# A change to a kernel

A Trainium2 kernel in raw Bass. Each change is traced through the code before it is run; then its result is given, and at the end why.

## The inputs

From the reference program:

~~~python
D_MODEL = 1024
BATCH = 1
SEQ = 512
DEPTH = 2
GRID_W = 64
CTX_LEN = 256
N_EVEN = (DEPTH + 1) // 2
N_ODD = DEPTH // 2
RMS_EPS = 1e-6
POOL_WIDTH = D_MODEL // 2
POOL_WINDOWS = (2, 4, 8, 16)
POOL_GROUP = POOL_WIDTH // len(POOL_WINDOWS)
HG_WIDTH = D_MODEL // 2
HG_HEAD_DIM = 128
HG_HEADS = HG_WIDTH // HG_HEAD_DIM
HG_CHUNK = 64
AB_IN = POOL_WIDTH + 5 * HG_WIDTH
AB_MIX = POOL_WIDTH + HG_WIDTH
ATT_HEAD_DIM = 128
ATT_HEADS = D_MODEL // ATT_HEAD_DIM
ATT_KV_HEADS = 2
ATT_GROUP = ATT_HEADS // ATT_KV_HEADS
ATT_IN = (ATT_HEADS + 2 * ATT_KV_HEADS) * ATT_HEAD_DIM
Q_BLOCK = 128
ROPE_THETA = 10000.0
FFN_HIDDEN = ((8 * D_MODEL + 3 * 256 - 1) // (3 * 256)) * 256
F32 = jnp.float32
N_A_LAYERS = DEPTH // 2
N_B_LAYERS = DEPTH - N_A_LAYERS
GATED_NORM_EPS = 1e-5
SSM_EXPAND = 2
SSM_D_INNER = SSM_EXPAND * D_MODEL
SSM_HEAD_DIM = 64
SSM_N_HEADS = SSM_D_INNER // SSM_HEAD_DIM
SSM_N_GROUPS = 8
SSM_D_STATE = 128
SSM_CONV = 4
SSM_CHUNK = 128
FFN_DIM = 2816
def setup_inputs(seed=0):
    out = dict(first_inputs(seed))
    for name, value in second_inputs(seed + 1).items():
        if name != "x":
            out[name + "_2"] = value
    return out
def setup_inputs(seed=0):
    import zlib
    import numpy as np
    out = dict(_drawn_inputs(seed))
    spreads = {}
    factors = {'norm_g': 2.796,
     'hg_lower': 8.0,
     'hg_onorm_g': 8.0,
     'att_qnorm_g': 8.0,
     'att_knorm_g': 8.0,
     'a_norm_2': 4.427,
     'ssm_conv_b_2': 4.906,
     'ssm_d_2': 200.0,
     'ssm_norm_2': 6.759,
     'kv_norm_2': 8.0,
     'b_norm_2': 8.0,
     'ffn_norm_2': 6.104}
    for name, (base, spread) in spreads.items():
        noise = np.random.default_rng([zlib.crc32(name.encode()), seed]).standard_normal(out[name].shape)
        drawn = base * np.exp(spread * noise) if base else spread * noise
        out[name] = __import__('jax').numpy.asarray(drawn.astype(out[name].dtype))
    for name, factor in factors.items():
        out[name] = (out[name] * factor).astype(out[name].dtype)
    return out
~~~

## The kernel

This version passes the check below. Parts that the changes do not touch are left out, as marked.

~~~python
import numpy as np
import concourse.bass as bass
from concourse import mybir
from contextlib import ExitStack
P = 128
D = 1024
ND = D // P
TL, TC = 512, 256
TA = TL + TC
HID = 2816
NH = HID // P
EPS = 1e-6
GEPS = 1e-5
RAW, SPL = 4, 2
KC = 11
NBANK = 4
# ... lines 17 to 22 left out
NSH = 32
# ... lines 24 to 41 left out
LN_EXP = "natural_log_exp_and_others"
def upto(taken, n, seed=0):
    return taken[0], taken[1] + n + seed
class Counts:
    def __init__(self, make):
        self.make, self.sems, self.at = make, {}, {}
# ... lines 48 to 53 left out
def build(nc, xT, ctxT, cvec, vecs, cst, ada0, ada1, w_ab_in, w_ab_out, w_pool, w_f0u, w_f0d, w_att_in, w_att_out,
# ... lines 55 to 58 left out
    with ctx:
# ... lines 60 to 69 left out
        K = 1024
# ... lines 71 to 77 left out
        w_hi = [seq(f"w_hi{i}", [P, KC, P], f32r) for i in range(SPL)]
        w_lo = [seq(f"w_lo{i}", [P, KC, P], f32r) for i in range(SPL)]
        x = seq("x", [P, ND, TL])
        vec = seq("vec", [P, NVEC])
        ones = seq("ones", [P, P])
        ident = seq("ident", [P, P])
        ssd_mask = seq("ssd_mask", [P, P])
        mods = [seq(f"mods{l}", [P, 2, 48]) for l in range(2)]
        gains = [seq(f"gains{l}", [P, 2, 4, ND]) for l in range(2)]
        epsv = seq("epsv", [P, 4])
        small = seq("small", [P, 64])
        rstd = seq("rstd", [P, TL])
        o_xc = o
        xc = seq("xc", [P, ND, TC])
        A0 = o
        two = [ctx.enter_context(nc.psum_tensor(f"two{i}", [P, 1024], f32)) for i in range(4)]
        ps = [two[i // 2][:, 512 * (i % 2):512 * (i % 2) + 512] for i in range(8)]
# ... lines 95 to 100 left out
        def arena(name, shape, off, dt=f32):
            return at(name, shape, A0 + off, dt)
        h_hi = arena("h_hi", [P, ND, TL], 0, f32r)
        h_lo = arena("h_lo", [P, ND, TL], 16 * K, f32r)
        y = arena("y", [P, ND, TL], 0)
        hid_hi = arena("hid_hi", [P, NH, TL], 32 * K, f32r)
        hid_lo = arena("hid_lo", [P, NH, TL], 76 * K, f32r)
        hidc_hi = arena("hidc_hi", [P, NH, TC], 32 * K, f32r)
        hidc_lo = arena("hidc_lo", [P, NH, TC], 54 * K, f32r)
        wk = [arena(f"wk{i}", [P, TL], 120 * K + 2 * K * i) for i in range(4)]
        c_hi = arena("c_hi", [P, ND, TC], 32 * K, f32r)
        c_lo = arena("c_lo", [P, ND, TC], 40 * K, f32r)
        cnt = Counts(lambda n: ctx.enter_context(nc.semaphore(n)))
        raw_ready = [cnt.take(f"raw_ready{i}", 0)[0] for i in range(RAW)]
        split_done = cnt.take("split_done", 0)[0]
        hi_done = cnt.take("hi_done", 0)[0]
        chunk_done = cnt.take("chunk_done", 0)[0]
        mm_free = cnt.take("mm_free", 0)[0]
# ... lines 119 to 124 left out
        def astep(ins):
            steps["act"] += 1
            ins.then_inc(act_step, 1)
            nc.scalar.wait_ge(act_step, steps["act"])
# ... lines 129 to 133 left out
        def sig(eng, ins, taken, n=1):
            sent[taken] = sent.get(taken, 0) + n
            ins.then_inc(taken[0], n)
            eng.wait_ge(*upto(taken, sent[taken]))
        progress = {"chunk": 0, "tile": 0, "phase_in": 0}
        phases = []
        class Phase:
            def __init__(self):
                phases.append(self)
            def sp(self, sp): pass
            def pool(self, pool): pass
            def act(self, act): pass
            def dve(self, dve): pass
            def pe(self, pe): pass
# ... lines 148 to 157 stand in the diff
                self.table, self.hi_act = table, hi_act
                self.chunk0, self.tile0 = progress["chunk"], progress["tile"]
                progress["chunk"] += tiles * parts
# ... lines 161 to 174 left out
            def sp(self, sp):
                def turn(i, a):
                    for j in range(RAW):
                        sp.wait_ge(split_done, self.chunk0 + RAW * i + j + 1)
                        src = self.w[bass.ds(RAW * i + j, 1)].rearrange("o p k f -> (o p) k f")
# ... lines 180 to 185 stand in the diff
                    for j in range(RAW):
                        s = j % SPL
                        c = self.chunk0 // RAW
# ... lines 189 to 195 stand in the diff
                                                w_hi[s][:, 0:self.kt].bitcast(f32), ALU.subtract).then_inc(split_done, 1)
                self.loops(pool, turn)
            def pe(self, pe):
                pe.wait_ge(mm_free, self.tile0 + NBANK)
# ... lines 200 to 215 left out
                def turn(i, a):
# ... lines 217 to 219 left out
                    for n in range(SPL if head else 0, self.per):
# ... lines 221 to 223 left out
                        for part in range(self.parts):
# ... lines 225 to 227 left out
                            for rhs, dst in ((self.rhs, ps[bank][:, 0:self.t]),) + (
                                    ((self.ctx_rhs, self.ctx_out(n)),) if both else ()):
                                for k in range(self.kt):
                                    kk = part * self.kt + k
                                    hi, lo = rhs(kk)
                                    nc.tensor.matmul(dst, w_hi[s][:, k], hi, start=kk == 0, stop=False)
                                    nc.tensor.matmul(dst, w_hi[s][:, k], lo, start=False, stop=False)
# ... lines 235 to 248 stand in the diff
                nc.scalar.copy(w_hi[j % SPL][:, 0:self.kt], w_raw[j][:, 0:self.kt]).then_inc(hi_done, 1)
            def after_chunk(self, act, i, j):
                act.wait_ge(chunk_done, SPL + self.chunk0 + RAW * i + j + 1)
                if j + SPL < RAW:
                    self.round_hi(act, i, j + SPL)
# ... lines 254 to 259 stand in the diff
                    self.loops(dve, lambda i, a: self.rows.dve(dve, i, a))
            def tile(self, i, n):
# ... lines 262 to 264 left out
            def out(self, n):
                return ps[self.bank(n)][:, 0:self.t]
            def ctx_out(self, n):
                return ps[4 + n][:, 0:TC]
            @property
# ... lines 270 to 277 stand in the diff
                progress["chunk"] += ND * parts
                progress["tile"] += ND
            def place(self, c):
                g, r = divmod(c, 4 * self.parts)
                part, t = divmod(r, 4)
                return 4 * g + t, part
            def tile_done(self, t):
                g, r = divmod(t, 4)
                return (chunk_done, SPL + self.chunk0 + 4 * self.parts * g + 4 * (self.parts - 1) + r + 1)
# ... lines 287 to 293 stand in the diff
                    n = self.chunk0 + c
                    sp.wait_ge(split_done, n + 1)
                    src = self.w[self.parts * t + part:self.parts * t + part + 1].rearrange("o p k f -> (o p) k f")
                    sp.dma_start(w_raw[n % RAW][:, 0:self.kt], src).then_inc(raw_ready[n % RAW], 16)
            def pool(self, pool):
                for c in range(ND * self.parts):
                    n = self.chunk0 + c
                    raw, hi, lo = w_raw[n % RAW][:, 0:self.kt], w_hi[n % SPL][:, 0:self.kt], w_lo[n % SPL][:, 0:self.kt]
                    pool.wait_ge(raw_ready[n % RAW], 16 * (n // RAW + 1))
                    pool.wait_ge(chunk_done, n + 1)
                    nc.gpsimd.tensor_scalar(hi, raw, 1.0, 1.0, ALU.mult, ALU.mult).then_inc(hi_done, 1)
                    pool.wait_ge(hi_done, n + 1)
                    nc.gpsimd.tensor_tensor(lo, raw, hi.bitcast(f32), ALU.subtract).then_inc(split_done, 1)
            def pe(self, pe):
                if self.gate:
                    pe.wait_ge(*self.gate)
                ended = 0
# ... lines 311 to 318 stand in the diff
                    for k in range(self.kt):
                        kk = part * self.kt + k
                        hi, lo = self.rhs(kk)
                        if self.k_gate and t == 0:
                            pe.wait_ge(*self.k_gate(kk))
                        nc.tensor.matmul(self.out(t), w_hi[n % SPL][:, k], hi, start=kk == 0, stop=False)
# ... lines 325 to 344 stand in the diff
                self.sq_ready, self.sq_summed = cnt.take("sq_ready", ND), cnt.take("sq_summed", ND)
                self.rstd_ready = cnt.take("rstd_ready", 1)
                self.done = upto(self.rstd_ready, 1)
            def dve(self, g, dve, t):
                dve.wait_ge(*g.tile_done(t))
                nc.vector.tensor_tensor(x[:, t], x[:, t], g.out(t), ALU.add).then_inc(mm_free, 1)
# ... lines 351 to 355 left out
            def pe(self, pe, t):
                pe.wait_ge(*upto(self.sq_ready, t + 1))
                nc.tensor.matmul(ps[6][:], ones[:], wk[2 + t % 2][:], start=t == 0, stop=t == ND - 1).then_inc(self.sq_summed[0], 1)
            def pe_end(self, pe): pass
            def dve_end(self, dve): pass
# ... lines 361 to 365 left out
        class NormAddTail:
# ... lines 367 to 372 left out
            def act(self, g, act, t):
# ... lines 374 to 377 left out
                nc.scalar.copy(y[:, t], g.out(t)).then_inc(mm_free, 1)
            def pe(self, pe, t):
                pe.wait_ge(*upto(self.sq_ready, t + 1))
                nc.tensor.matmul(ps[6][:], ones[:], wk[2 + t % 2][:], start=t == 0, stop=t == ND - 1).then_inc(self.sq_summed[0], 1)
            def act_end(self, act):
                nc.scalar.preload_act_table_set(LN_EXP)
# ... lines 384 to 389 stand in the diff
                        act.wait_ge(*upto(self.sq_summed, ND + k - 1))
                    nc.scalar.activation(wk[2 + k % 2][:], x[:, k], ACT.Square, scale=1.0 / 32).then_inc(self.sq_ready[0], 1)
                act.wait_ge(*upto(self.sq_summed, 2 * ND))
                astep(nc.scalar.activation(rstd[:], ps[6][:], ACT.Ln, bias=epsv[:, 0:1]))
                sig(nc.scalar, nc.scalar.activation(rstd[:], rstd[:], ACT.Exp, scale=-0.5), self.rstd_ready)
            def pe_end(self, pe):
# ... lines 396 to 401 stand in the diff
                for k in range(ND + 1):
                    if k < ND:
                        nc.vector.scalar_tensor_tensor(wk[k % 2][:], y[:, k], self.gain(k), rstd[:], ALU.mult, ALU.mult).then_inc(self.scaled[0], 1)
# ... lines 405 to 410 stand in the diff
                self.src, self.nt, self.t, self.count, self.eps, self.gate = src, nt, t, count, eps, gate
# ... lines 412 to 465 left out
            def __init__(self, xt, yt, nt, t, gain, rms, gate=None):
                super().__init__()
                self.x, self.y, self.nt, self.t, self.gain, self.rms, self.gate = xt, yt, nt, t, gain, rms, gate
                self.scaled, self.added = cnt.take("y_scaled", nt), cnt.take("x_added", nt)
            def ready(self, k):
                return (self.added[0], self.added[1] + k + 1)
# ... lines 472 to 485 left out
        ada_used = cnt.take("ada_used", 0)[0]
        ada_in = [cnt.take(f"ada_in{i}", 0)[0] for i in range(2)]
        class AdaBufs:
            def __init__(self, name, off):
                self.raw = [arena(f"{name}_raw{i}", [P, D], off + 4 * K * i) for i in range(2)]
                self.c = arena(f"{name}_c", [P, 2, D], off + 8 * K)
                self.junk = [arena(f"{name}_junk{i}", [P, D], off + (16 + 4 * i) * K) for i in range(2)]
        class AdaC(Phase):
            def __init__(self, bufs, gate):
                super().__init__()
                self.bufs, self.gate = bufs, gate
                self.c_in, self.c_ready = cnt.take("c_in", 32), cnt.take("c_ready", 1)
# ... lines 498 to 502 left out
            def act(self, act):
                act.wait_ge(*upto(self.c_in, 32))
                sig(nc.scalar, nc.scalar.activation(self.bufs.c[:, :], self.bufs.c[:, :], ACT.Silu), self.c_ready)
            def dve(self, dve):
                dve.wait_ge(*upto(self.c_ready, 1))
        class AdaRows:
            def __init__(self, w, layer, bufs):
                self.w, self.layer, self.bufs, self.m0 = w, layer, bufs, 48 * layer
            def load(self, sp, n, j):
                sp.wait_ge(ada_used, 2 * (self.m0 + n) + 2)
                sp.dma_start(self.bufs.raw[j][:], self.w[bass.ds(n, 1)].rearrange("o p k -> (o p) k")).then_inc(ada_in[j], 16)
            def chunk(self, dve, n, pairs, j):
                dve.wait_ge(ada_in[j], 16 * (pairs + 1))
                for v in range(2):
                    dve.wait_ge(ada_used, 4 + 2 * (self.m0 + n) + v - 1)
                    nc.vector.scalar_tensor_tensor(self.bufs.junk[v][:], self.bufs.raw[j][:], 1.0, self.bufs.c[:, v], ALU.mult, ALU.mult,
                                                   accum_out=mods[self.layer][:, v, bass.ds(n, 1)]).then_inc(ada_used, 1)
        class AdaTurns:
            def __init__(self, rows, first, per, until):
                self.rows, self.first, self.per, self.until = rows, first, per, until
            def sp(self, sp, i, a, j):
                if a < self.until:
                    for q in range(j * self.per // RAW, (j + 1) * self.per // RAW):
                        self.rows.load(sp, self.first + self.per * i + q, q % 2)
            def dve(self, dve, i, a, part=0, parts=1):
# ... lines 528 to 548 stand in the diff
                self.rows, self.n = rows, n
            def sp(self, sp):
                with sp.Fori(0, self.n // 2) as i:
                    for j in range(2):
                        self.rows.load(sp, 2 * i + j, j)
            def dve(self, dve):
                with dve.Fori(0, self.n // 2) as i:
                    for j in range(2):
                        self.rows.chunk(dve, 2 * i + j, self.rows.m0 // 2 + i, j)
# ... lines 558 to 578 left out
        LAT, CTX = slice(TC, TA), slice(0, TC)
# ... lines 580 to 601 left out
            def __init__(self):
                super().__init__()
                self.val = loaded(2)
                self.diff, self.lb = cnt.take("lb_diff", 1), cnt.take("lb_ready", 1)
# ... lines 606 to 610 left out
            def dve(self, dve):
                sig(nc.vector, nc.vector.tensor_tensor(small[:, 24:32], V("hg_lower", 0, 8), V("hg_lower", 8, 8), ALU.subtract), self.diff)
                dve.wait_ge(self.lb[0], self.lb[1] + 1)
                vstep(nc.vector.tensor_scalar(omlv, lbv, -1.0, 1.0, ALU.mult, ALU.add))
            def act(self, act):
                act.wait_ge(self.diff[0], self.diff[1] + 1)
                sig(nc.scalar, nc.scalar.activation(lbv, small[:, 24:32], ACT.Sigmoid), self.lb)
        class Windows:
            def __init__(self, edges):
                self.edges = edges
                self.ready = cnt.take("pool_y", 4)
# ... lines 622 to 653 left out
        mix_hi = [arena(f"mix_hi{k}", [P, TA], (48 + 3 * (k if k < 4 else 8 + 4 * (k - 4))) * K, f32r) for k in range(8)]
        mix_lo = [arena(f"mix_lo{k}", [P, TA], (48 + 3 * (4 + k if k < 3 else 10 if k == 3 else 9 + 4 * (k - 4))) * K, f32r) for k in range(8)]
        TAIL_POOL = {2: (0, 3), 3: (1,), 4: (2,)}
        class Hgrn(Phase):
# ... lines 658 to 689 left out
            def ready(self, *use):
                return upto(self.in_ps, self.uses.index(use) + 1)
# ... lines 692 to 707 left out
            def sp(self, sp):
                sp.wait_ge(*upto(self.windows.ready, 4))
                sp.dma_start(p_w[:, :, :], w_pool).then_inc(phase_in, 16)
# ... lines 711 to 860 left out
            def dve(self, dve):
# ... lines 862 to 894 left out
                for h in range(HEADS + 1):
# ... lines 896 to 937 left out
                    if t >= 0:
                        dve.wait_ge(*upto(self.mix_hi, t + 1))
                        nc.vector.tensor_tensor(mix_lo[4 + t][:], z[:, 11 + 4 * t], mix_hi[4 + t][:].bitcast(f32), ALU.subtract).then_inc(self.mix_lo[0], 1)
            def prod(self, h, d, l, flat=False):
# ... lines 942 to 949 stand in the diff
                    for j in range(n * g.parts, (n + 1) * g.parts) if g.hi_act else ():
                        g.after_chunk(act, i, j)
                    act.wait_ge(chunk_done, g.tile(i, n))
                    ins = nc.scalar.copy(dst[:, bass.ds(g.per * i + n, 1)].rearrange("p o t -> p (o t)"), g.out(n))
                    if cdst is not None:
                        ins = nc.scalar.copy(cdst[:, bass.ds(g.per * i + n, 1)].rearrange("p o t -> p (o t)"), g.ctx_out(n))
# ... lines 956 to 963 stand in the diff
            def act(self, g, act, i, a):
                for q in range(2):
                    act.wait_ge(chunk_done, g.tile(i, 2 * q))
                    if g.hi_act:
                        g.after_chunk(act, i, 2 * q)
                    nc.scalar.activation(wk[q][:, 0:self.t], g.out(2 * q), ACT.Silu).then_inc(self.silu[0], 1)
                    if g.hi_act:
# ... lines 971 to 976 stand in the diff
                    dve.wait_ge(chunk_done, g.tile(i, 2 * q + 1))
                    dve.wait_ge(self.silu[0], self.silu[1] + 2 * i + q + 1)
                    nc.vector.tensor_tensor(val, wk[q][:, 0:self.t], val, ALU.mult).then_inc(self.gated[0], 1)
# ... lines 980 to 987 stand in the diff
        r_sq = [arena(f"r_sq{i}", [P, TA], (32 + 3 * i) * K) for i in range(2)]
# ... lines 989 to 1159 left out
                        sig(nc.vector, nc.vector.tensor_tensor(self.units[m]["lo"], ps[6 + m % 2][:, 0:P], self.units[m]["hi"].bitcast(f32),
                                                               ALU.subtract), self.att_lo)
# ... lines 1162 to 1188 left out
            def __init__(self):
                self.first, self.tap, self.out = cnt.take("conv_first", 32), cnt.take("conv_tap", 2 * 32), cnt.take("conv_out", 32)
# ... lines 1191 to 1462 left out
            def __init__(self, layer):
                self.layer = layer
                self.first, self.tap = cnt.take("ffn_first", 2 * NH), cnt.take("ffn_tap", 4 * NH)
                self.silu, self.gated, self.hi = cnt.take("ffn_silu", NH), cnt.take("ffn_gated", NH), cnt.take("hid_hi_ready", NH)
# ... lines 1467 to 1501 left out
            def __init__(self):
                super().__init__()
# ... lines 1504 to 1517 left out
            def act(self, act):
                act.sem_inc(mm_free, NBANK)
                act.wait_ge(const_in, 64)
                act.wait_ge(dve_step, 1)
            def pool(self, pool):
                pool.sem_inc(split_done, RAW)
            def pe(self, pe):
                pe.sem_inc(chunk_done, SPL)
                pe.wait_ge(dve_step, 1)
                pe.wait_ge(const_in, 64)
        class Store(Phase):
            def __init__(self, rms):
                super().__init__()
                self.rms, self.scaled = rms, cnt.take("out_scaled", ND)
            def dve(self, dve):
                dve.wait_ge(*self.rms.done)
                for k in range(ND):
                    sig(nc.vector, nc.vector.scalar_tensor_tensor(y[:, k], x[:, k], V("final_norm", k), rstd[:], ALU.mult, ALU.mult), self.scaled)
# ... lines 1536 to 1541 left out
        xt, xct = lambda k: x[:, k], lambda k: xc[:, k]
        yt, yct = lambda k: y[:, k], lambda k: yc[:, k]
        hhi, hlo = lambda k: h_hi[:, k], lambda k: h_lo[:, k]
        hrhs = lambda k: (h_hi[:, k], h_lo[:, k])
        crhs = lambda k: (c_hi[:, k], c_lo[:, k])
        hcrhs = lambda k: (h_hi[:, k, 0:TC], h_lo[:, k, 0:TC])
        always = lambda k: (const_in, 64)
        gain = lambda v, q, l=0: lambda k: gains[l][:, v, q, k:k + 1]
        shift = lambda v, q, l=0: lambda k: mods[l][:, v, 24 * q + k:24 * q + k + 1]
        vgain = lambda name, i=0: lambda k: V(name, i + k)
        same = lambda g: lambda k: g
# ... lines 1553 to 1557 left out
        ada = AdaEnd(0, 0, 16, (0,), (ada_used, 4 + 2 * 16))
# ... lines 1559 to 1564 left out
        turns0 = AdaTurns(rows0, 16, 8, 4)
        gm = Gemm(w_ab_in, 24, 1, 8, hrhs, ctx_rhs=crhs, evac_act=z_evac_act, peel=(1, 2, 3, 4, 5), gate=ap.done, rows=turns0,
# ... lines 1567 to 1600 stand in the diff
        o1_lo = [arena(f"o1_lo{h}", [P, TL], (90 + 2 * h) * K, f32r) for h in range(8)]
        def z1_evac(g, act, i, a):
            for n in range(4):
                act.wait_ge(chunk_done, g.tile(i, n))
                dst = z1[:, bass.ds(4 * i + n, 1)].rearrange("p o t -> p (o t)")
                ins = nc.scalar.copy(dst[:, 0:TL], g.out(n))
                if a == 2:
                    ins = nc.scalar.copy(dst[:, TL:TA], g.ctx_out(n))
# ... lines 1609 to 1613 left out
        gm = Gemm(w_att_in, 12, 1, 8, hrhs, ctx_rhs=crhs, ctx_from=8, evac_act=z1_evac, peel=(2,), gate=ap.done)
# ... lines 1615 to 1622 left out
        gm = OutGemm(w_att_out, 1, 8, lambda k: (o1_hi[k][:], o1_lo[k][:]), r, gate=at_.done)
        ap = Apply(xt, ND, TL, gain(0, 2, 1), shift(0, 1, 1), hhi, hlo, r)
        r = NormAddTail(gain(0, 3, 1))
        gm = ffn_add(w_f1u, w_f1d, ap, Swiglu(TL, hid_hi, hid_lo), r)
        ap = Apply(xt, ND, TL, vgain("a_norm"), None, hhi, hlo, r)
        sc = SsmConv()
        gm = Gemm(w_ssm, 48, 1, 8, hrhs, evac_act=sc.act, evac_dve=sc.dve, peel=(4,), gate_k=ap.tile_ready, table=ACT.Silu)
# ... lines 1630 to 1634 left out
        gm = OutGemm(w_ssm_out, 2, 8, lambda k: (ssm_hi[k][:], ssm_lo[k][:]), r, gate=s.done)
# ... lines 1636 to 1648 left out
        gm = Gemm(w_kv, 12, 1, 8, hrhs, evac_act=y_evac(kv), gate_k=ap.tile_ready)
        ap = Apply(xt, ND, TL, vgain("b_norm"), None, hhi, hlo, r, gate=gm.all_read)
        gm = Gemm(w_q, 24, 1, 8, hrhs, evac_act=y_evac(q2), gate_k=ap.tile_ready)
# ... lines 1652 to 1667 left out
        gm = OutGemm(w_o, 1, 8, lambda k: (o2_hi[k][:], o2_lo[k][:]), r, gate=at_.done)
        r = conv_ffn(1, w_f3u, w_f3d, r)
        Store(r)
        SEEDS = [(cnt.sems[n], v) for n, v in (("ada_used", 4),) if n in cnt.sems]
# ... lines 1672 to 1720 left out
        same = (q_ - k_) % d == 0
# ... lines 1722 to 1736 left out
    def chunks(w, kt, order=None):
# ... lines 1738 to 1793 left out
~~~

## The check

Each version is built for the chip and then run in the instruction-level simulator with its race detector on. The run must end, and the outputs must be finite and agree with the reference within bounds. A version can fail by a data race, a semaphore race, a deadlock, NaN or inf, wrong values, a read of memory that it has not written, or a refusal by the build. The simulator fills memory that was never written with NaN and refuses most reads of bytes that still belong to an earlier tile.

## Change 1, to the kernel above

~~~diff
--- before.py
+++ after.py
@@ -148,10 +148,18 @@
         def loaded(n_dmas):
             progress["phase_in"] += n_dmas
             return 16 * progress["phase_in"]
+        class Side:
+            def sp(self, sp, i, j): pass
+            def act_first(self, act): pass
+            def dve_first(self, dve): pass
+            def act(self, act, i, q): pass
+            def dve(self, dve, i, q): pass
+            def pe(self, pe, i, n): pass
         class Gemm(Phase):
             def __init__(self, w, tiles, parts, kt, rhs, t=TL, ctx_rhs=None, ctx_from=0, evac_act=None, evac_dve=None,
-                         peel=(), gate=None, gate_k=None, rows=None, table=None, hi_act=False):
+                         peel=(), gate=None, gate_k=None, rows=None, table=None, hi_act=False, side=None):
                 super().__init__()
+                self.side = side or Side()
                 self.w, self.tiles, self.parts, self.kt, self.rhs, self.t = w, tiles, parts, kt, rhs, t
                 self.ctx_rhs, self.ctx_from = ctx_rhs, ctx_from
                 self.evac_act, self.evac_dve, self.gate, self.gate_k, self.rows = evac_act, evac_dve, gate, gate_k, rows
@@ -180,6 +188,7 @@
                         sp.dma_start(w_raw[j][:, 0:self.kt], src).then_inc(raw_ready[j], 16)
                         if self.rows:
                             self.rows.sp(sp, i, a, j)
+                        self.side.sp(sp, i, j)
                 self.loops(sp, turn)
             def pool(self, pool):
                 def turn(i, a):
@@ -189,7 +198,7 @@
                         pool.wait_ge(raw_ready[j], 16 * (c + i + 1))
                         pool.wait_ge(chunk_done, self.chunk0 + RAW * i + j + 1)
                         pool.sem_inc(waited, 1)
-                        if not self.hi_act:
+                        if not self.hi_act or a == 0 and j < SPL:
                             nc.gpsimd.tensor_scalar(w_hi[s][:, 0:self.kt], w_raw[j][:, 0:self.kt], 1.0, 1.0, ALU.mult, ALU.mult).then_inc(hi_done, 1)
                         pool.wait_ge(hi_done, self.chunk0 + RAW * i + j + 1)
                         nc.gpsimd.tensor_tensor(w_lo[s][:, 0:self.kt], w_raw[j][:, 0:self.kt],
@@ -235,14 +244,13 @@
                                     last = nc.tensor.matmul(dst, w_lo[s][:, k], hi, start=False,
                                                             stop=kk == self.parts * self.kt - 1)
                             last.then_inc(chunk_done, 1)
+                        self.side.pe(pe, i, n)
                 self.loops(pe, turn, self.pe_peel)
             def act(self, act):
                 if self.evac_act:
                     if self.table is not None:
                         nc.scalar.preload_act_table(self.table)
-                    for j in range(SPL if self.hi_act else 0):
-                        act.wait_ge(chunk_done, self.chunk0 + j + 1)
-                        self.round_hi(act, 0, j)
+                    self.side.act_first(act)
                     self.loops(act, lambda i, a: self.evac_act(self, act, i, a))
             def round_hi(self, act, i, j):
                 act.wait_ge(raw_ready[j], 16 * (self.chunk0 // RAW + i + 1))
@@ -254,6 +262,7 @@
                 elif i < self.turns - 1:
                     self.round_hi(act, i + 1, j + SPL - RAW)
             def dve(self, dve):
+                self.side.dve_first(dve)
                 if self.evac_dve:
                     self.loops(dve, lambda i, a: self.evac_dve(self, dve, i, a))
                 elif self.rows:
@@ -270,8 +279,10 @@
             def all_read(self):
                 return (mm_free, NBANK + self.tile0 + self.tiles)
         class OutGemm(Phase):
-            def __init__(self, w, parts, kt, rhs, tail, gate=None, k_gate=None, bank_gate=None, banks=(4, 5, 7, 0)):
+            def __init__(self, w, parts, kt, rhs, tail, gate=None, k_gate=None, bank_gate=None, banks=(4, 5, 7, 0), t=TL,
+                         ctx_rhs=None, ctx_banks=(), side=None):
                 super().__init__()
+                self.t, self.ctx_rhs, self.ctx_banks, self.side = t, ctx_rhs, ctx_banks, side or Side()
                 self.w, self.parts, self.kt, self.rhs, self.tail = w, parts, kt, rhs, tail
                 self.gate, self.k_gate, self.bank_gate, self.banks = gate, k_gate, bank_gate, banks
                 self.chunk0, self.tile0 = progress["chunk"], progress["tile"]
@@ -287,7 +298,9 @@
             def tile_read(self, t):
                 return (mm_free, NBANK + self.tile0 + t + 1)
             def out(self, t):
-                return ps[self.banks[t % 4]][:, 0:TL]
+                return ps[self.banks[t % len(self.banks)]][:, 0:self.t]
+            def ctx_out(self, t):
+                return ps[self.ctx_banks[t % len(self.ctx_banks)]][:, 0:TC]
             def sp(self, sp):
                 for c in range(ND * self.parts):
                     t, part = self.place(c)
@@ -311,8 +324,8 @@
                 for c in range(ND * self.parts):
                     t, part = self.place(c)
                     n = self.chunk0 + c
-                    if part == 0 and t >= 4:
-                        pe.wait_ge(*self.tile_read(t - 4))
+                    if part == 0 and t >= len(self.banks):
+                        pe.wait_ge(*self.tile_read(t - len(self.banks)))
                     elif part == 0 and t == 3 and self.bank_gate:
                         pe.wait_ge(*self.bank_gate)
                     pe.wait_ge(split_done, RAW + n + 1)
@@ -325,20 +338,28 @@
                         nc.tensor.matmul(self.out(t), w_hi[n % SPL][:, k], lo, start=False, stop=False)
                         last = nc.tensor.matmul(self.out(t), w_lo[n % SPL][:, k], hi, start=False,
                                                 stop=kk == self.parts * self.kt - 1)
+                    for k in range(self.kt if self.ctx_rhs else 0):
+                        hi, lo = self.ctx_rhs(k)
+                        nc.tensor.matmul(self.ctx_out(t), w_hi[n % SPL][:, k], hi, start=k == 0, stop=False)
+                        nc.tensor.matmul(self.ctx_out(t), w_hi[n % SPL][:, k], lo, start=False, stop=False)
+                        last = nc.tensor.matmul(self.ctx_out(t), w_lo[n % SPL][:, k], hi, start=False, stop=k == self.kt - 1)
                     last.then_inc(chunk_done, 1)
                     if part == self.parts - 1:
                         ended += 1
                         if ended >= 2:
                             self.tail.pe(pe, ended - 2)
+                        self.side.pe(pe, t, 0)
                 self.tail.pe(pe, ND - 1)
                 self.tail.pe_end(pe)
             def act(self, act):
                 for t in range(ND):
                     self.tail.act(self, act, t)
+                    self.side.act(act, t, 0)
                 self.tail.act_end(act)
             def dve(self, dve):
                 for t in range(ND):
                     self.tail.dve(self, dve, t)
+                    self.side.dve(dve, t, 0)
                 self.tail.dve_end(dve)
         class AddTail:
             def __init__(self):
@@ -384,6 +405,7 @@
                 act.wait_ge(*upto(self.sq_summed, ND))
                 astep(nc.scalar.activation(rstd[:], ps[6][:], ACT.Ln, bias=epsv[:, 0:1]))
                 sig(nc.scalar, nc.scalar.activation(rstd[:], rstd[:], ACT.Exp, scale=-0.5), self.rstd_ready)
+                self.act_middle(act)
                 for k in range(ND):
                     act.wait_ge(*upto(self.added, k + 1))
                     if k >= 2:
@@ -396,6 +418,7 @@
                 for k in range(ND):
                     pe.wait_ge(*upto(self.sq_ready, ND + k + 1))
                     nc.tensor.matmul(ps[6][:], ones[:], wk[2 + k % 2][:], start=k == 0, stop=k == ND - 1).then_inc(self.sq_summed[0], 1)
+            def act_middle(self, act): pass
             def dve(self, g, dve, t): pass
             def dve_end(self, dve):
                 dve.wait_ge(*upto(self.rstd_ready, 1))
@@ -405,6 +428,55 @@
                     if k >= 1:
                         dve.wait_ge(*upto(self.scaled, k))
                         sig(nc.vector, nc.vector.tensor_tensor(x[:, k - 1], x[:, k - 1], wk[(k - 1) % 2][:], ALU.add), self.added)
+        yc = arena("yc", [P, ND, TC], 40 * K)
+        yc2 = arena("yc2", [P, ND, TC], 0)
+        csq = [arena(f"csq{i}", [P, TC], (32 + i) * K) for i in range(2)]
+        rstd_y = arena("rstd_y", [P, TC], 110 * K)
+        rstd_c = arena("rstd_c", [P, TC], 128 * K)
+        class BothTail(NormAddTail):
+            def __init__(self, gain):
+                super().__init__(gain)
+                self.csq_ready, self.csq_summed = cnt.take("csq_ready", ND), cnt.take("csq_summed", ND)
+                self.c_rstd = cnt.take("c_rstd", 1)
+            def act(self, g, act, t):
+                act.wait_ge(*g.tile_done(t))
+                if t >= 2:
+                    act.wait_ge(*upto(self.csq_summed, t - 1))
+                nc.scalar.activation(wk[2 + t % 2][:], g.out(t), ACT.Square, scale=1.0 / 32).then_inc(self.sq_ready[0], 1)
+                nc.scalar.activation(csq[t % 2][:], g.ctx_out(t), ACT.Square, scale=1.0 / 32).then_inc(self.csq_ready[0], 1)
+                nc.scalar.copy(y[:, t], g.out(t))
+                nc.scalar.copy(yc[:, t], g.ctx_out(t)).then_inc(mm_free, 1)
+            def pe(self, pe, t):
+                super().pe(pe, t)
+                pe.wait_ge(*upto(self.csq_ready, t + 1))
+                nc.tensor.matmul(ps[7][:, 0:TC], ones[:], csq[t % 2][:], start=t == 0, stop=t == ND - 1).then_inc(self.csq_summed[0], 1)
+            def act_middle(self, act):
+                act.wait_ge(*upto(self.csq_summed, ND))
+                astep(nc.scalar.activation(rstd_y[:], ps[7][:, 0:TC], ACT.Ln, bias=epsv[:, 0:1]))
+                nc.scalar.activation(rstd_y[:], rstd_y[:], ACT.Exp, scale=-0.5).then_inc(self.c_rstd[0], 1)
+        class YTail:
+            def __init__(self, dst, t):
+                self.dst, self.t = dst, t
+                self.sq_ready, self.sq_summed = cnt.take("sq_ready", ND), cnt.take("sq_summed", ND)
+                self.rstd_ready = cnt.take("rstd_ready", 1)
+                self.done = upto(self.rstd_ready, 1)
+            def act(self, g, act, t):
+                act.wait_ge(*g.tile_done(t))
+                if t >= 2:
+                    act.wait_ge(*upto(self.sq_summed, t - 1))
+                nc.scalar.activation(wk[2 + t % 2][:, 0:self.t], g.out(t), ACT.Square, scale=1.0 / 32).then_inc(self.sq_ready[0], 1)
+                nc.scalar.copy(self.dst[:, t], g.out(t)).then_inc(mm_free, 1)
+            def pe(self, pe, t):
+                pe.wait_ge(*upto(self.sq_ready, t + 1))
+                nc.tensor.matmul(ps[6][:, 0:self.t], ones[:], wk[2 + t % 2][:, 0:self.t], start=t == 0, stop=t == ND - 1).then_inc(self.sq_summed[0], 1)
+            def act_end(self, act):
+                nc.scalar.preload_act_table_set(LN_EXP)
+                act.wait_ge(*upto(self.sq_summed, ND))
+                astep(nc.scalar.activation(rstd[:, 0:self.t], ps[6][:, 0:self.t], ACT.Ln, bias=epsv[:, 0:1]))
+                sig(nc.scalar, nc.scalar.activation(rstd[:, 0:self.t], rstd[:, 0:self.t], ACT.Exp, scale=-0.5), self.rstd_ready)
+            def pe_end(self, pe): pass
+            def dve(self, g, dve, t): pass
+            def dve_end(self, dve): pass
         class Rms(Phase):
             def __init__(self, src, nt, t, count, eps, gate, dst=None, bufs=None):
                 super().__init__()
@@ -528,21 +600,112 @@
                 if a < self.until:
                     for q in range(part * self.per // parts, (part + 1) * self.per // parts):
                         self.rows.chunk(dve, self.first + self.per * i + q, (self.rows.m0 + self.first) // 2 + (self.per // 2) * i + q // 2, q % 2)
-        class AdaPairs:
-            def __init__(self, rows, first, pairs, per, lag):
-                self.rows, self.first, self.pairs, self.per, self.lag = rows, first, pairs, per, lag
+        row_raw = [arena(f"row_raw{i}", [P, D], (64 + 4 * i if i < 2 else 112 + 4 * (i - 2)) * K) for i in range(4)]
+        row_c = arena("row_c", [P, 2, D], 112 * K)
+        row_junk = arena("row_junk", [P, D], 128 * K)
+        class RowsSide(Side):
+            def __init__(self, w, tail):
+                self.w, self.tail = w, tail
+                self.row_in = [cnt.take(f"row_in{i}", 0)[0] for i in range(4)]
+                self.used = cnt.take("row_used", 96)
+                self.c_in, self.c_ready = cnt.take("row_c_in", 32), cnt.take("row_c_ready", 1)
+                self.scaled, self.added = cnt.take("y_scaled", ND), cnt.take("x_added", ND)
+                self.done = upto(self.used, 96)
             def load(self, sp, p):
-                if self.first <= p < self.pairs:
-                    for j in range(2):
-                        self.rows.load(sp, 2 * p + j, j)
-            def sp(self, sp, i, a, j):
-                if j % (RAW // self.per) == 0:
-                    self.load(sp, self.first + self.per * i + j * self.per // RAW - self.lag)
-            def dve(self, dve, i, a, part=0, parts=1):
-                for p in range(self.first + self.per * i + part * self.per // parts, self.first + self.per * i + (part + 1) * self.per // parts):
-                    if p < self.pairs:
-                        for j in range(2):
-                            self.rows.chunk(dve, 2 * p + j, self.rows.m0 // 2 + p, j)
+                if not 0 <= p < 24:
+                    return
+                if p == 1:
+                    sp.wait_ge(*upto(self.c_ready, 1))
+                elif p >= 2:
+                    sp.wait_ge(*upto(self.used, 4 * p - 4))
+                for j in range(2):
+                    b = 2 * (p % 2) + j
+                    sp.dma_start(row_raw[b][:], self.w[2 * p + j:2 * p + j + 1].rearrange("o p k -> (o p) k")).then_inc(self.row_in[b], 16)
+            def sp(self, sp, i, j):
+                if i == 0 and j == 3:
+                    sp.wait_ge(*upto(self.tail.rstd_ready, 1))
+                    for v in range(2):
+                        sp.dma_start(row_c[:, v], cvec[v:v + 1, :].to_broadcast([P, D])).then_inc(self.c_in[0], 16)
+                if j == 1:
+                    self.load(sp, 3 * (i - 1))
+                if j == 3:
+                    self.load(sp, 3 * (i - 1) + 1)
+                if j == 0:
+                    self.load(sp, 3 * (i - 2) + 2)
+            def act_first(self, act):
+                act.wait_ge(*upto(self.c_in, 32))
+                for v in range(2):
+                    ins = nc.scalar.activation(two[2 + v][:], row_c[:, v], ACT.Silu)
+                ins.then_inc(self.c_ready[0], 1)
+            def dve_first(self, dve):
+                dve.wait_ge(*upto(self.tail.c_rstd, 1))
+                for k in range(ND + 1):
+                    if k < ND:
+                        nc.vector.scalar_tensor_tensor(wk[2 + k % 2][:, 0:TC], yc[:, k], gains[0][:, 1, 1, k:k + 1], rstd_y[:], ALU.mult, ALU.mult).then_inc(self.scaled[0], 1)
+                    if k >= 1:
+                        dve.wait_ge(*upto(self.scaled, k))
+                        sig(nc.vector, nc.vector.tensor_tensor(xc[:, k - 1], xc[:, k - 1], wk[2 + (k - 1) % 2][:, 0:TC], ALU.add), self.added)
+                dve.wait_ge(*upto(self.c_ready, 1))
+            def dve(self, dve, i, q):
+                for p in (3 * i, 3 * i + 1) if q == 0 else (3 * i + 2,):
+                    for j in range(2 if p < 24 else 0):
+                        n, raw = 2 * p + j, row_raw[2 * (p % 2) + j]
+                        dve.wait_ge(self.row_in[2 * (p % 2) + j], 16 * (p // 2 + 1))
+                        if n:
+                            dve.wait_ge(*upto(self.used, 2 * n - 1))
+                        nc.vector.scalar_tensor_tensor(row_junk[:], raw[:], 1.0, two[2][:], ALU.mult, ALU.mult,
+                                                       accum_out=mods[1][:, 0, n:n + 1]).then_inc(self.used[0], 1)
+                        nc.vector.scalar_tensor_tensor(raw[:], raw[:], 1.0, two[3][:], ALU.mult, ALU.mult,
+                                                       accum_out=mods[1][:, 1, n:n + 1]).then_inc(self.used[0], 1)
+        ch_sq = arena("ch_sq", [P, ND, TC], 24 * K)
+        ch_hi = arena("ch_hi", [P, ND, TC], 16 * K, f32r)
+        ch_lo = arena("ch_lo", [P, ND, TC], 24 * K, f32r)
+        class CtxNormSide(Side):
+            def __init__(self, gain, shift):
+                self.gain, self.shift = gain, shift
+                self.sq, self.sum, self.c_rstd = cnt.take("cn_sq", 1), cnt.take("cn_sum", 1), cnt.take("c_rstd", 1)
+                self.scaled, self.hi, self.lo = cnt.take("cn_scaled", ND), cnt.take("cn_hi", ND), cnt.take("cn_lo", ND)
+                self.done = upto(self.lo, ND)
+            def act(self, act, t, q):
+                if t == 0:
+                    nc.scalar.activation(ch_sq[:, :, :], xc[:, :, :], ACT.Square, scale=1.0 / 32).then_inc(self.sq[0], 1)
+                    nc.scalar.preload_act_table_set(LN_EXP)
+                if t == 1:
+                    act.wait_ge(*upto(self.sum, 1))
+                    astep(nc.scalar.activation(rstd_c[:], ps[1][:, 0:TC], ACT.Ln, bias=epsv[:, 0:1]))
+                    nc.scalar.activation(rstd_c[:], rstd_c[:], ACT.Exp, scale=-0.5).then_inc(self.c_rstd[0], 1)
+                if t == 2:
+                    for k in range(ND):
+                        act.wait_ge(*upto(self.scaled, k + 1))
+                        nc.scalar.activation(ch_hi[:, k], wk[k % 2][:, 0:TC], ACT.Identity, bias=self.shift(k)).then_inc(self.hi[0], 1)
+            def pe(self, pe, t, q):
+                if t == 1:
+                    pe.wait_ge(*upto(self.sq, 1))
+                    for k in range(ND):
+                        last = nc.tensor.matmul(ps[1][:, 0:TC], ones[:], ch_sq[:, k], start=k == 0, stop=k == ND - 1)
+                    last.then_inc(self.sum[0], 1)
+            def dve(self, dve, t, q):
+                if t == 2:
+                    dve.wait_ge(*upto(self.c_rstd, 1))
+                    for k in range(ND + 1):
+                        if k < ND:
+                            nc.vector.scalar_tensor_tensor(wk[k % 2][:, 0:TC], xc[:, k], self.gain(k), rstd_c[:], ALU.mult, ALU.mult).then_inc(self.scaled[0], 1)
+                        if k >= 1:
+                            dve.wait_ge(*upto(self.hi, k))
+                            nc.vector.scalar_tensor_tensor(ch_lo[:, k - 1], wk[(k - 1) % 2][:, 0:TC], self.shift(k - 1), ch_hi[:, k - 1].bitcast(f32), ALU.add, ALU.subtract).then_inc(self.lo[0], 1)
+        class LatAddSide(Side):
+            def __init__(self, gain, tail):
+                self.gain, self.tail = gain, tail
+                self.scaled, self.added = cnt.take("y_scaled", ND), cnt.take("x_added", ND)
+                self.done = upto(self.added, ND)
+            def dve_first(self, dve):
+                dve.wait_ge(*self.tail.done)
+                for k in range(ND + 1):
+                    if k < ND:
+                        nc.vector.scalar_tensor_tensor(wk[2 + k % 2][:], y[:, k], self.gain(k), rstd[:], ALU.mult, ALU.mult).then_inc(self.scaled[0], 1)
+                    if k >= 1:
+                        dve.wait_ge(*upto(self.scaled, k))
+                        sig(nc.vector, nc.vector.tensor_tensor(x[:, k - 1], x[:, k - 1], wk[2 + (k - 1) % 2][:], ALU.add), self.added)
         class AdaFirst(Phase):
             def __init__(self, rows, n):
                 super().__init__()
@@ -942,8 +1105,6 @@
                 n = TA >> l
                 v = hg_t[d][:, TA - 2 * n:TA - n] if l else z[:, 9 + 4 * h + d]
                 return v if flat else v.rearrange("p (n s) -> p n s", s=2)
-        yc = arena("yc", [P, ND, TC], 32 * K)
-        yc2 = arena("yc2", [P, ND, TC], 0)
         def y_evac(dst, cdst=None):
             def act(g, act, i, a):
                 for n in range(g.per):
@@ -956,8 +1117,8 @@
                     ins.then_inc(mm_free, 1)
             return act
         class Swiglu:
-            def __init__(self, t, hi_buf, lo_buf, rows=None):
-                self.t, self.hi_buf, self.lo_buf, self.rows = t, hi_buf, lo_buf, rows
+            def __init__(self, t, hi_buf, lo_buf):
+                self.t, self.hi_buf, self.lo_buf = t, hi_buf, lo_buf
                 self.silu, self.gated, self.hi = cnt.take("silu_ready", NH), cnt.take("swiglu_gated", NH), cnt.take("hid_hi_ready", NH)
             def hid(self, buf, i, q):
                 return buf[:, bass.ds(2 * i + q, 1), 0:self.t].rearrange("p o t -> p (o t)")
@@ -971,6 +1132,7 @@
                         g.after_chunk(act, i, 2 * q + 1)
                     act.wait_ge(self.gated[0], self.gated[1] + 2 * i + q + 1)
                     nc.scalar.copy(self.hid(self.hi_buf, i, q), g.out(2 * q + 1)).then_inc(self.hi[0], 1)
+                    g.side.act(act, i, q)
             def dve(self, g, dve, i, a):
                 for q in range(2):
                     val = g.out(2 * q + 1)
@@ -980,8 +1142,7 @@
                     dve.wait_ge(self.hi[0], self.hi[1] + 2 * i + q + 1)
                     nc.vector.tensor_tensor(self.hid(self.lo_buf, i, q), val, self.hid(self.hi_buf, i, q).bitcast(f32),
                                             ALU.subtract).then_inc(mm_free, 2)
-                    if self.rows:
-                        self.rows.dve(dve, i, a, q, 2)
+                    g.side.dve(dve, i, q)
         r_cos = arena("r_cos", [P, TL], 121 * K)
         r_sin = arena("r_sin", [P, TL], 123 * K)
         r_rot = arena("r_rot", [P, P], 125 * K)
@@ -1567,34 +1728,29 @@
                   evac_dve=lambda g, dve, i, a: turns0.dve(dve, i, a) if a < 4 else wins.dve(g, dve, a - 4))
         AdaEnd(0, 16, 48, (1, 2, 3), (ada_used, 4 + 2 * 48))
         hg = Hgrn(gm.all_read, wins)
-        gm = Gemm(w_ab_out, 8, 1, 8, lambda k: (mix_hi[k][:, LAT], mix_lo[k][:, LAT]), ctx_rhs=lambda k: (mix_hi[k][:, CTX], mix_lo[k][:, CTX]),
-                  evac_act=y_evac(y, yc), gate_k=lambda k: upto(hg.pool_lo, 4) if k < 4 else upto(hg.mix_lo, k - 3))
-        r = Rms(yt, ND, TL, D, 0, same(gm.all_read))
-        re = Residual(xt, yt, ND, TL, gain(0, 1), r)
-        r = Rms(yct, ND, TC, D, 0, same(re.ready(ND - 1)))
-        rc = Residual(xct, yct, ND, TC, gain(1, 1), r)
-        def ffn(up, down, t, rhs, ap, evac, dst, hi_buf=hid_hi, lo_buf=hid_lo, rows=(None, None), peel=()):
-            g = Gemm(up, 2 * NH, 1, 8, rhs, t=t, evac_act=evac.act, evac_dve=evac.dve, gate_k=ap.tile_ready, table=ACT.Silu, rows=rows[0], peel=peel, hi_act=rows[0] is not None)
-            return Gemm(down, 8, 2, KC, lambda k: (hi_buf[:, k, 0:t], lo_buf[:, k, 0:t]), t=t, evac_act=y_evac(dst), gate=g.all_read, rows=rows[1], peel=(1, 2, 3) if rows[1] else (), hi_act=rows[1] is not None)
+        tail = BothTail(gain(0, 1))
+        gm = OutGemm(w_ab_out, 1, 8, lambda k: (mix_hi[k][:, LAT], mix_lo[k][:, LAT]), tail, ctx_rhs=lambda k: (mix_hi[k][:, CTX], mix_lo[k][:, CTX]),
+                     k_gate=lambda k: upto(hg.pool_lo, 4) if k < 4 else upto(hg.mix_lo, k - 3), banks=(0, 1, 2), ctx_banks=(3, 4, 5))
         def ffn_add(up, down, ap, evac, tail):
             g = Gemm(up, 2 * NH, 1, 8, hrhs, evac_act=evac.act, evac_dve=evac.dve, gate_k=ap.tile_ready, table=ACT.Silu)
             return OutGemm(down, 2, KC, lambda k: (hid_hi[:, k], hid_lo[:, k]), tail,
                            k_gate=lambda k: (mm_free, NBANK + g.tile0 + 2 * k + 2), bank_gate=(mm_free, NBANK + g.tile0 + 42))
-        r = Rms(xt, ND, TL, D, 0, same(rc.ready(ND - 1)))
-        ap = Apply(xt, ND, TL, gain(0, 2), shift(0, 1), hhi, hlo, r)
-        gm = ffn(w_f0u, w_f0d, TL, hrhs, ap, Swiglu(TL, hid_hi, hid_lo), y)
-        r = Rms(yt, ND, TL, D, 0, same(gm.all_read))
-        re = Residual(xt, yt, ND, TL, gain(0, 3), r)
-        r = Rms(xct, ND, TC, D, 0, same(re.ready(ND - 1)))
-        ap = Apply(xct, ND, TC, gain(1, 2), shift(1, 1), lambda k: h_hi[:, k, 0:TC], lambda k: h_lo[:, k, 0:TC], r)
-        ada_bufs1 = AdaBufs("ada1", 76 * K)
-        rows1 = AdaRows(ada1, 1, ada_bufs1)
-        AdaC(ada_bufs1, gm.all_read)
-        turns1 = (AdaPairs(rows1, 0, 19, 2, 3), AdaPairs(rows1, 19, 24, 2, 0))
-        gm = ffn(w_f0u, w_f0d, TC, hcrhs, ap, Swiglu(TC, hidc_hi, hidc_lo, turns1[0]), yc2, hidc_hi, hidc_lo, rows=turns1, peel=tuple(range(1, 11)))
-        ada = AdaEnd(1, 0, 48, (0, 1, 2, 3), (ada_used, 4 + 4 * 48))
-        r = Rms(lambda k: yc2[:, k], ND, TC, D, 0, same(gm.all_read))
-        rc = Residual(xct, lambda k: yc2[:, k], ND, TC, gain(1, 3), r)
+        ap = Apply(xt, ND, TL, gain(0, 2), shift(0, 1), hhi, hlo, tail)
+        rows1 = RowsSide(ada1, tail)
+        sw = Swiglu(TL, hid_hi, hid_lo)
+        gu = Gemm(w_f0u, 2 * NH, 1, 8, hrhs, evac_act=sw.act, evac_dve=sw.dve, gate_k=ap.tile_ready, table=ACT.Silu, side=rows1, peel=tuple(range(1, 11)))
+        tail = YTail(y, TL)
+        cn = CtxNormSide(gain(1, 2), shift(1, 1))
+        gm = OutGemm(w_f0d, 2, KC, lambda k: (hid_hi[:, k], hid_lo[:, k]), tail, gate=rows1.done,
+                     k_gate=lambda k: (mm_free, NBANK + gu.tile0 + 2 * k + 2), bank_gate=(mm_free, NBANK + gu.tile0 + 42), side=cn)
+        sw = Swiglu(TC, hidc_hi, hidc_lo)
+        la = LatAddSide(gain(0, 3), tail)
+        gu = Gemm(w_f0u, 2 * NH, 1, 8, lambda k: (ch_hi[:, k], ch_lo[:, k]), t=TC, evac_act=sw.act, evac_dve=sw.dve, gate=cn.done, table=ACT.Silu,
+                  peel=tuple(range(1, 11)), hi_act=True, side=la)
+        tail = YTail(yc2, TC)
+        gm = OutGemm(w_f0d, 2, KC, lambda k: (hidc_hi[:, k], hidc_lo[:, k]), tail, gate=gu.all_read, t=TC)
+        ada = AdaEnd(1, 0, 48, (0, 1, 2, 3), rows1.done)
+        rc = Residual(xct, lambda k: yc2[:, k], ND, TC, gain(1, 3), tail)
         z1 = arena("z1", [P, 12, TA], 48 * K)
         v1 = arena("v1", [P, 12, P], 84 * K)
         o1_hi = [arena(f"o1_hi{h}", [P, TL], (48 + 3 * h) * K, f32r) for h in range(8)]
~~~

### Trace

1. Hunks in order.
 - `Side` class. `Gemm` gains `side`.
 - Pool rounds w_hi for `a == 0 and j < SPL` even with `hi_act`; ACT's opening `round_hi` calls go (w_hi, `hi_done`).
 - `OutGemm`: `t`, ctx matmuls, bank lists, side calls.
 - `act_middle`; `BothTail` (csq 32-34K, yc 40-48K, rstd_y 110K, ps[7]); `YTail` (ps[6], wk[2..3]).
 - `RowsSide` (row_raw 64-72K and 112-120K, row_c 112-120K, row_junk 128-132K, two[2], two[3]).
 - `CtxNormSide` (ch_* 16-32K, ps[1], rstd_c); `LatAddSide`.
 - `Swiglu` calls the side. Layer 0 is rewired; the second w_f0u Gemm has `hi_act=True`, `gate=cn.done`.

2. w_ab_out. Main banks are 0,1,2, ctx banks 3,4,5, sums in 6 and 7. Tile 3 waits `tile_read(0)`, which ACT raises on the yc copy, after its y copy. Can PE overwrite bank 0 or 3 while ACT reads? No: that increment follows both copies on a strict FIFO engine. Tile 0 touches bank 0 after `pool_lo` and bank 3 only after every `mix_lo`. Weight index `parts*t+part` is linear as before.

3. BothTail. ACT at t>=2 waits `csq_summed` t-1; PE sums sq, then csq, for each tile, so both wk[2+t%2] and csq[t%2] are released. `act_middle` waits csq_summed 8, which PE's `tail.pe(pe, 7)` delivers. rstd_y at 110-111K lies in mix_hi[7] (108-111K). Is PE still reading it? The eighth csq sum follows all main matmuls in PE order, so no.

4. Row buffers. row_c and row_raw[2..3] share 112-120K. Pair 1 is the first load there and waits `c_ready`, which the second Silu raises. Pair p>=2 waits used 4p-4, exactly the end of pair p-2. row_c itself loads after `rstd_ready` 1, hence after PE's last mix_lo[7] (111-114K) read.

5. Row buffers against hid. row_raw[0..1] at 64-72K are hid_hi[16..19]. Pair 22 is consumed in turn 7, q=0; ACT writes hid_hi[16] in turn 8 after a `gated` increment DVE makes later. n=47 waits used 93, which covers n=45's last write of raw. row_raw[2..3] meet hid_lo[18..21], written by DVE in turns 9 and 10, after pair 23 in turn 7. This closes.

6. Does the row stream deadlock? Pair 0 loads at SP turn 1 j=1, after chunk 1's split. Pair 2 loads at turn 2 j=0 after chunk 4's split, which needs PE chunk 2 only. Middle, pair 11: turn 5 j=0 needs chunk 16's split and PE chunk 14, whose bank needs tile 10 from turn 2; DVE wants pair 11 in turn 3, q=1. Last, pair 23: turn 9 j=0 needs chunk 32's split, PE chunk 30 and tile 26 (turn 6), plus used 88 (pair 21, turn 7 q=0); DVE wants it in turn 7, q=1. No cycle.

7. PSUM for rows. Silu outputs fill banks 4-7. ACT's earlier reads of ps[4..7] precede them in its own queue and are covered by its own `astep` waits, and the sums PE wrote there were waited for. DVE takes one PSUM input per instruction, which is legal. The down OutGemm reuses banks 4,5,7 under `gate=rows1.done`, so rows have ended.

8. CtxNormSide. ps[1] is written after tile 1's second part, when k_gate has already awaited all 44 mm_free counts. ch_lo overlays ch_sq; DVE writes it after `c_rstd`, itself after the sum. wk[0..1] alternate: iteration k-1 waited `hi` k-1, so wk[k%2] is free. `cn.done` covers ch_hi because each lo waits hi. ACT t=2 and DVE t=2 hand over tile by tile without a cycle.

9. LatAddSide and second YTail. yc2 overlays y; DVE read y in `dve_first` before any mm_free of that Gemm, and PE waits `gu.all_read`. wk[2..3] and rstd are ordered the same way. The arena reaches 132K, but NVEC and the capacity lines are left out, so the total cannot be formed.

10. hi_act Gemm, call its first chunk C. Pool turn 0: chunk 0 runs `tensor_scalar(w_hi[0]...)` +1, `wait_ge(hi_done, C+1)`, then the lo subtraction with split_done +1. Chunk 1 runs `tensor_scalar(w_hi[1]...)` +1, then `wait_ge(hi_done, C+2)`. Chunks 2 and 3 are rounded by ACT: Swiglu waits tile 0, and `after_chunk(act, 0, 0)` waits chunk_done SPL+C+1, then `round_hi(j=2)` waits raw_ready[2] and copies with hi_done +1.

11. Can ACT's increment for chunk 2 come before Pool's for chunk 1? ACT needs PE to finish chunk 0. PE chunk 0 needs split_done of chunk 0 and `cn.done`; neither involves Pool's chunk 1. raw_ready[2] comes from SP, whose wait there concerns a chunk of the previous phase. So hi_done may read C+2 from Pool's chunk 0 and ACT's chunk 2 while w_hi[1] is still being rounded, and Pool's wait is met by the wrong increment. No other wait stands between Pool's rounding of w_hi[1] and the subtraction that reads it, so that wait carries the w_hi[1] dependency.

12. Do removed or hidden lines order this? The removed loop put roundings 0, 1, 2 on ACT alone, one FIFO, so hi_done rose in chunk order. PE's `head` path could tie chunks 0 and 1 together, but its condition is in left-out lines; this Gemm has `gate`, not `gate_k`. `waited` is incremented by Pool with no printed waiter. Turn 1 onward has ACT as sole rounder. In the following OutGemm, Pool has waited for every earlier hi_done, so that handover is ordered.

13. Weighing. Row buffers, PSUM banks and context buffers close by named waits. The two-engine increments of `hi_done` in turn 0 stay unordered on the printed lines. Usual timing would have Pool finish first and give right values, but a detector that goes by ordering should report the wait for C+2. The forecast is a semaphore race; the remaining doubt is PE's hidden head code.

Verdict before the run: it fails with a semaphore race (chance of passing: 32 in 100).

### Result

The version deadlocked.

~~~text
DeadlockException: Deadlock detected!
simulate(): machine quiescent with 62 timeline(s) still parked — deadlock:
  core 0 I-14441: parked on SemWait { wait: SyncWait { sync_type: semaphore, id: 107, ant_name: Some("mm_free"), wait_mode: sem_ge_imm, wait_value: Some(90), wait_reg: None }, receive_overhead_ns: 29 }
  core 0 I-14463
~~~

## Trying a fix

The first entry, I-14441, waits for `mm_free` to reach 90; the message is cut after I-14463. The printed tile counts are 24, 8, 44 and 8, so the first `gu` has `tile0` 32 and the second 84. The first w_f0d `OutGemm` gives `k_gate=lambda k: (mm_free, NBANK + gu.tile0 + 2 * k + 2)`, which is evaluated only when `pe` is emitted. By then `gu` names the second `Gemm`, so k = 0 asks for 4 + 84 + 2 = 90 instead of 38. Only 80 can have been reached there, and the rest needs this phase's matmuls. The new line that assigns `gu` again set it off. The repair binds the first `tile0` at construction. `bank_gate`, `gu.all_read` and `ffn_add`'s local `g` are already safe; `hg` shows no second printed assignment.

~~~diff
--- before.py
+++ after.py
@@ -1743,5 +1743,5 @@
         cn = CtxNormSide(gain(1, 2), shift(1, 1))
         gm = OutGemm(w_f0d, 2, KC, lambda k: (hid_hi[:, k], hid_lo[:, k]), tail, gate=rows1.done,
-                     k_gate=lambda k: (mm_free, NBANK + gu.tile0 + 2 * k + 2), bank_gate=(mm_free, NBANK + gu.tile0 + 42), side=cn)
+                     k_gate=lambda k, tile0=gu.tile0: (mm_free, NBANK + tile0 + 2 * k + 2), bank_gate=(mm_free, NBANK + gu.tile0 + 42), side=cn)
         sw = Swiglu(TC, hidc_hi, hidc_lo)
         la = LatAddSide(gain(0, 3), tail)
~~~

The gates become 38 to 80, all reached by the first w_f0u phase, so the cycle is gone. No memory or count changes. The deadlock hid everything after it, notably the context `Gemm`, where Pool and ACT both raise `hi_done` in turn 0: ACT's increment for chunk 2 is unordered with Pool's for chunk 1 unless the left-out `head` lines join the two chunks. That, and unprinted capacity and norm lines, is the remaining risk. Chance of passing: 62 in 100.

The patched version failed with a data race.

~~~text
RaceCondition: Single-core race (core 0)
WRITE(wk0_77) without proper synchronization with prior op READ(wk0_77) which is DVE instruction #637, but this WRITE is only synchronized with DVE instructions through #635.
Prior Instruction I-7489 : DVE TensorScalarPtr wait:S[cn_hi]>=1 out=[dt.float32r@ch_lo_97_set:[[2048, 128], [1, 256]]] in=[dt.float32@wk0_77_set:[[512, 128], [1, 256]], dt.float32@mods0_62_set+72:[[96, 128], [1, 1]], dt.float32@ch_hi_96_set:[[2048, 128], [1, 256]]] op0=AluOpType.add reverse0=False op1=AluOpType.subtract reverse1=False apply_transpose=False is_tensor_scalar_addr=False is_scalar_tensor_tensor=True is_tensor_tensor_scan=False negate_second_output=False  update:S[cn_lo]++1
[cut]
~~~

### A second try, on top of the first

The deadlock is gone; a fault it hid now shows, in a cut message. I-7489 is the first lo instruction of `CtxNormSide.dve`, DVE #637, reading `wk[0]`. #635 and #636 scale tiles 0 and 1; #638 scales tile 2 into `wk[0]`. DVE has by then waited only `hi` 1, which orders it after #635. Step 8 looked at ACT's read and missed DVE's own. Iteration k reuses the tile that the lo of k-2 reads, so it must wait for `lo` k-1. `LatAddSide` and `RowsSide.dve_first` wait on each add through `sig`. Step 11's `hi_done` race is a like gap: ACT's rounding of chunk 2 needs chunk 1's `split_done`, RAW + C + 2, first. `after_chunk` can supply it.

~~~diff
--- before.py
+++ after.py
@@ -259,4 +259,5 @@
                 act.wait_ge(chunk_done, SPL + self.chunk0 + RAW * i + j + 1)
                 if j + SPL < RAW:
+                    act.wait_ge(split_done, RAW + self.chunk0 + RAW * i + j + 2)
                     self.round_hi(act, i, j + SPL)
                 elif i < self.turns - 1:
@@ -689,4 +690,6 @@
                     dve.wait_ge(*upto(self.c_rstd, 1))
                     for k in range(ND + 1):
+                        if 2 <= k < ND:
+                            dve.wait_ge(*upto(self.lo, k - 1))
                         if k < ND:
                             nc.vector.scalar_tensor_tensor(wk[k % 2][:, 0:TC], xc[:, k], self.gain(k), rstd_c[:], ALU.mult, ALU.mult).then_inc(self.scaled[0], 1)
~~~

At k = 2 DVE waits for the first lo, already issued on its own queue, and so on to k = 7, so the wait cannot block. The new ACT waits ask for splits of chunks 1 and 2, whose roundings precede them, and Pool's next `hi_done` increment from ACT then follows Pool's wait. No cycle or space is added. Left-out lines and later phases, hidden until now, may still hold another race. Chance of passing: 77 in 100.

The patched version passed the check.

The run confirms that both faults reported earlier are gone, in the simulator, not on a chip. It does not prove the `after_chunk` hunk: no run tested it alone or reported `hi_done`, and the race rests partly on left-out `head` lines. That wait needs to hold for j = 0 in turn 0 only; elsewhere ACT's roundings follow one another, so the hunk orders more than is needed. The second try also says that ACT's rounding of chunk 2 needs chunk 1's `split_done`; that is stricter than the rule. An increment that a wait did not count is safe when it is ordered after the wait or after the increments that the wait counted, so an order after Pool's rounding of chunk 1 would be enough.

## Why change 1 failed

The deciding rule is Python's late binding, visible in the code: a lambda looks up a name when it is called. The old down `Gemm` was protected by `gate=g.all_read`, a tuple computed at once from a local name. A chip would hang too: the Trainium skill's page on debugging hangs lists unsatisfiable semaphore waits as a cause.

The second fault's rule comes from the detector: a DVE instruction that writes over a buffer without itself reading it has to be ordered after the last read, even one by DVE itself.

The trace in hindsight. Step 8 went wrong at "k_gate has already awaited all 44 mm_free counts": it took `gu` as the Gemm bound when the lambda was written. The later `gu = Gemm(...)` in the same hunk, with `phases.append(self)`, would have shown the rebinding. Step 6's search for a cycle covered only the row stream.

Step 8 also called `wk[k%2]` free after the `hi` wait, which covers ACT's read but not DVE's own. The check reported this once the deadlock was gone.

The race on `hi_done` in steps 10 to 12 was never reported: both failing runs stopped earlier, and it was not run in isolation. The patched version orders ACT's rounding of chunk 2 after Pool's split of chunk 1. The old kernel was protected by ACT rounding every chunk of such a Gemm.

To carry over. When a change hands a phase a lambda that names a variable and phases are emitted later, look for a later rebinding of that name, then compute the wait value with the final binding against the count reachable at that point. When a buffer is reused, list its readers on every engine, the writing engine included.
